# A change to a kernel

A Trainium2 kernel in raw Bass. Each change is traced through the code before it is run; then its result is given, and at the end why.

## The inputs

From the reference program:

~~~python
D_MODEL = 1024
BATCH = 1
SEQ = 256
DEPTH = 2
DEC_BATCH = 8
DEC_SEQ = 4
PAST_LEN = 2048
PAGE_SIZE = 128
N_MIXERS = 2
N_MLSTM_LAYERS = (DEPTH + 1) // 2
N_NSA_LAYERS = DEPTH // 2
NORM_EPS = 1e-6
M_HEADS = 8
M_DK = D_MODEL // 16
M_DV = D_MODEL // M_HEADS
M_CHUNK = 64
M_PROJ = 2 * M_HEADS * M_DK + 2 * M_HEADS * M_DV + 2 * M_HEADS
A_HEADS = 16
A_KV = 4
A_REP = A_HEADS // A_KV
A_DH = D_MODEL // A_HEADS
ROT_DIM = A_DH // 4
ROPE_THETA = 500000.0
CMP_STRIDE = 16
CMP_LEN = 2 * CMP_STRIDE
CMP_HID = A_DH
SEL_BLK = 64
N_SEL = 16
WINDOW = 512
SEL_QBLK = 64
WIN_QBLK = 128
A_QW = A_HEADS * A_DH
A_KVW = 3 * 2 * A_KV * A_DH
A_PROJ = A_QW + A_KVW + 3 * A_HEADS
ATTN_SCALE = A_DH ** -0.5
P_HEADS = 8
P_NKEYS = 128
P_EXPERTS = P_NKEYS * P_NKEYS
P_QDIM = 256
P_TOPK = 16
P_TOK_BLK = 256
kernel_name = 'hybrid_mlstm_nsa_peer_step'
~~~

The reference program's inputs, by name, type and shape:

~~~text
x_prompt: float32 [1, 256, 1024]
x_sample: float32 [8, 4, 1024]
cache_cmp_kv: float32 [1, 160, 128, 2, 4, 64]
cache_sel_kv: float32 [1, 160, 128, 2, 4, 64]
state_win_kv: float32 [1, 8, 512, 2, 4, 64]
state_C: float32 [1, 8, 8, 64, 128]
state_n: float32 [1, 8, 8, 64]
state_m: float32 [1, 8, 8]
page_table: int32 [8, 16]
norm_mix: float32 [2, 1024]
norm_ffn: float32 [2, 1024]
norm_final: float32 [1024]
mlstm_w_in: float32 [1, 1024, 3088]
mlstm_b_i: float32 [1, 8]
mlstm_b_f: float32 [1, 8]
mlstm_head_norm: float32 [1, 1024]
mlstm_w_out: float32 [1, 1024, 1024]
nsa_w_in: float32 [1, 1024, 2608]
nsa_b_gate: float32 [1, 16, 3]
nsa_cmp_w1: float32 [1, 2, 32, 64, 64]
nsa_cmp_b1: float32 [1, 2, 64]
nsa_cmp_w2: float32 [1, 2, 64, 64]
nsa_w_out: float32 [1, 1024, 1024]
peer_w_q: float32 [2, 1024, 2048]
peer_sub_keys: float32 [2, 8, 2, 128, 128]
peer_u: float32 [2, 16384, 1024]
peer_v: float32 [2, 16384, 1024]
~~~

## The kernel

This version passes the check below. Parts that the changes do not touch are left out, as marked.

~~~python
from contextlib import ExitStack
import numpy as np
import concourse.bass as bass
from concourse import mybir
F32 = mybir.dt.float32
I32 = mybir.dt.int32
U32 = mybir.dt.uint32
ALU = mybir.AluOpType
ACT = mybir.ActivationFunctionType
AX = mybir.AxisListType
P = 128
D = 1024
DC = D // P
SEQ = 256
DEC_B, DEC_S = 8, 4
NDEC = DEC_B * DEC_S
NTOK = SEQ + NDEC
TILES = [(0, 128), (128, 128), (256, NDEC)]
NT = len(TILES)
# ... lines 20 to 23 left out
AH, AG, AR, ADH = 16, 4, 4, 64
ROT = ADH // 4
CSTR, CLEN = 16, 32
SBLK, NSEL = 64, 16
WIN = 512
PAST, PAGE = 2048, 128
NPAGE = PAST // PAGE
PH, PK, PTOP = 8, 128, 16
AQW, AKVW = AH * ADH, 6 * AG * ADH
def constants():
    at, cols = {}, []
    def put(name, a):
        a = np.asarray(a, np.float32)
        full = np.zeros((P, int(np.prod(a.shape[1:]))), np.float32)
# ... lines 38 to 55 left out
    put("iota16", np.tile(np.arange(PTOP), (P, 1)))
    half = ROT // 2
# ... lines 58 to 79 left out
class Chain:
    def __init__(self, engine, sem):
        self.engine, self.sem, self.n = engine, sem, 0
    def __call__(self, instruction):
        self.n += 1
        instruction.then_inc(self.sem, 1)
        self.engine.wait_ge(self.sem, self.n)
class Stage:
    def __init__(self, nc, name):
        self.nc, self.name, self.sems, self.stack = nc, name, [], ExitStack()
    def __enter__(self):
        return self
    def sb(self, name, shape, dt=F32):
        return self.stack.enter_context(self.nc.sbuf_tensor(f"{self.name}_{name}", shape, dt))
    def ps(self, name, shape, dt=F32):
        return self.stack.enter_context(self.nc.psum_tensor(f"{self.name}_{name}", shape, dt))
    def sem(self, name):
        s = self.nc.alloc_semaphore(f"{self.name}_{name}")
        self.sems.append(s)
        return s
    def __exit__(self, *exc):
        self.stack.close()
        if exc[0] is None:
# ... lines 103 to 105 left out
def view(tile, name, rows=None):
    at, shape = CONST_AT[name]
    n = int(np.prod(shape[1:]))
    a = tile[0:(rows or shape[0]), at:at + n]
    if len(shape) == 3:
        a = a.rearrange("p (a b) -> p a b", a=shape[1])
# ... lines 112 to 118 stand in the diff
        ss = st.sb("ss", [P, 3 * NT])
        tr = [st.ps(f"tr{i}", [P, 4, P]) for i in range(4)]
        vec = st.sem("vec")
# ... lines 122 to 125 left out
        copied = st.sem("copied")
        groups = [(t, g) for t in range(NT) for g in range(DC // 4)]
        with nc.Block() as block:
            @block.vector
            def _(dve):
                step = Chain(dve, vec)
# ... lines 132 to 136 left out
                dve.wait_ge(gain_in, 16)
                for t, (_, n) in enumerate(TILES):
                    dve.wait_ge(root_ready, t + 1)
                    step(dve.reciprocal(ss[0:n, 2 * NT + t:2 * NT + t + 1], ss[0:n, t:t + 1]))
                    dve.scalar_tensor_tensor(out=h[0:n, t, :], in0=M.x[0:n, t, :],
                                             scalar=ss[0:n, 2 * NT + t:2 * NT + t + 1], in1=gain_b[0:n, :],
# ... lines 143 to 148 stand in the diff
                    if k >= 4:
                        pe.wait_ge(copied, k - 3)
                    for c in range(4):
                        mm = pe.transpose(tr[k % 4][:, c, 0:n], h[0:n, t, (4 * g + c) * P:(4 * g + c + 1) * P],
                                          M.ident[0:n, 0:n])
                    mm.then_inc(turned, 1)
            @block.scalar
            def _(act):
# ... lines 157 to 162 stand in the diff
                    act.activation(M.h_T[:, 4 * g:4 * g + 4, t0:t0 + n], tr[k % 4][:, :, 0:n],
                                   ACT.Copy).then_inc(copied, 1)
def turn_stage(nc, name, M, src):
    with Stage(nc, name) as st:
        tr = [st.ps(f"tr{i}", [P, 4, P]) for i in range(4)]
        turned = st.sem("turned")
        copied = st.sem("copied")
        groups = [(t, g) for t in range(NT) for g in range(DC // 4)]
        with nc.Block() as block:
            @block.tensor
            def _(pe):
                for k, (t, g) in enumerate(groups):
                    n = TILES[t][1]
                    if k >= 4:
                        pe.wait_ge(copied, k - 3)
# ... lines 178 to 182 left out
            def _(act):
                for k, (t, g) in enumerate(groups):
                    t0, n = TILES[t]
                    act.wait_ge(turned, k + 1)
                    act.activation(M.h_T[:, 4 * g:4 * g + 4, t0:t0 + n], tr[k % 4][:, :, 0:n],
                                   ACT.Copy).then_inc(copied, 1)
WB = 512
WRING = 3
def project_stage(nc, name, M, weight, jobs, gain=None, turn=None, loads=None):
    w_view = weight.rearrange("(c p) n -> p c n", p=P)
    with Stage(nc, name) as st:
        w = st.sb("w", [P, WRING, DC, WB])
        gain_b = st.sb("gain", [P, D]) if gain is not None else None
        w_in = [st.sem(f"w_in{i}") for i in range(WRING)]
        gain_in = st.sem("gain_in")
# ... lines 198 to 200 left out
        with nc.Block() as block:
            @block.sync
            def _(sp):
                if gain is not None:
                    sp.dma_start(gain_b[:], gain.partition_broadcast(P)).then_inc(gain_in, 16)
                for j in range(min(WRING, len(jobs))):
                    load(sp, j)
# ... lines 208 to 212 left out
        summed = st.sem("summed")
        stored = st.sem("stored")
# ... lines 215 to 219 left out
        with nc.Block() as block:
            @block.sync
            def _(sp):
                for j in range(WRING, len(jobs)):
                    sp.wait_ge(summed, ends[j - WRING])
                    load(sp, j)
            if loads is not None:
                @block.gpsimd
                def _(pool):
                    loads(pool)
            @block.tensor
            def _(pe):
                for q, (j, k) in enumerate(outs):
                    _, n, kind, _ = jobs[j]
                    pe.wait_ge(w_in[j % WRING], 16 * (j // WRING + 1))
                    if q >= 8:
                        pe.wait_ge(stored, q - 7)
# ... lines 237 to 244 left out
                    mm.then_inc(summed, 1)
            if jobs[0][2] == "add":
                @block.vector
                def _(dve):
                    for q, (j, k) in enumerate(outs):
                        col, n, _, _ = jobs[j]
                        nt = TILES[k][1]
                        dve.wait_ge(summed, q + 1)
                        dve.tensor_tensor(M.x[0:nt, k, col:col + n], acc[q % 8][0:nt, 0:n],
                                          M.x[0:nt, k, col:col + n], ALU.add).then_inc(stored, 1)
            else:
                @block.scalar
                def _(act):
                    for q, (j, k) in enumerate(outs):
                        _, n, kind, dst = jobs[j]
                        place, func, scale = dst(k)
                        act.wait_ge(summed, q + 1)
# ... lines 262 to 266 left out
                        act.activation(place, src, func, scale=scale).then_inc(stored, 1)
def add_jobs():
    return [(c, WB, "add", None) for c in range(0, D, WB)]
def mlstm_stage(nc, M, I, O):
    with Stage(nc, "mx") as outer:
# ... lines 272 to 275 left out
        gates = outer.sb("gates", [P, NT, 2 * MH])
# ... lines 277 to 287 left out
            def _(dve):
                dve.memset(v[:, :, :, MDV:VW], 1.0).then_inc(zeroed, 1)
                dve.memset(gates[:], 0.0).then_inc(zeroed, 1)
                dve.wait_ge(zeroed, 2)
# ... lines 292 to 320 left out
        with Stage(nc, "mr") as st:
# ... lines 322 to 354 left out
            vec, sca, ten = st.sem("vec"), st.sem("sca"), st.sem("ten")
# ... lines 356 to 359 left out
            scored, weighed, probs = st.sem("scored"), st.sem("weighed"), st.sem("probs")
            summed, carried, joined = st.sem("summed"), st.sem("carried"), st.sem("joined")
            ms_ready, rt_ready = st.sem("ms_ready"), st.sem("rt_ready")
            out_done, prep = st.sem("out_done"), st.sem("prep")
            pooled, spread, gained, kws_ready = (st.sem(n) for n in ("pooled", "spread", "gained", "kws_ready"))
# ... lines 365 to 675 left out
NPC = SEQ // CSTR - 1
# ... lines 677 to 680 left out
class Compressor:
    def __init__(self, nc, st, n, key_out, value_out):
# ... lines 683 to 688 left out
        self.second = st.sb("second", [ADH, 2, AG, P])
# ... lines 690 to 694 left out
        self.ps_k = ps_out[:, 0:2 * P].rearrange("p (a n) -> p a n", a=2)
# ... lines 696 to 699 left out
        self.copied = [st.sem("copied_act"), st.sem("copied_dve")]
# ... lines 701 to 723 left out
    def turn(self, pe, b, k):
# ... lines 725 to 728 left out
        pe.wait_ge(self.copied[k % 2], (GK // 2) * b + k // 2 + 1)
# ... lines 730 to 733 left out
    def product(self, pe, b, k):
        n, e, c, kk = self.n, k // 8, (k // 4) % 2, k % 4
        pe.wait_ge(self.copied[k % 2], (GK // 2) * b + k // 2 + 2)
# ... lines 737 to 769 left out
    def copy(self, engine, b, k):
        n = self.n
        engine.wait_ge(self.turned, GK * b + k + 1)
        engine.wait_ge(self.multiplied, GK * b + k + 1)
        for l in range(2):
            for g2 in range(2):
                dst = self.sub_T[ADH * l:ADH * l + ADH, k % 4].rearrange("p (a g) n -> p a g n", g=2)[:, :, g2, 0:n]
                src = self.tr[k % 2][ADH * g2:ADH * g2 + ADH, 2 * l:2 * l + 2, 0:n]
                ins = engine.activation(dst, src, ACT.Copy) if k % 2 == 0 else engine.tensor_copy(dst, src)
        ins.then_inc(self.copied[k % 2], 1)
    def split(self, act, b, c):
# ... lines 781 to 783 left out
        act.activation(self.second[:, c, :, 0:n], self.ps_h[c][ADH:P, :, 0:n], ACT.Copy).then_inc(self.second_ready, 1)
# ... lines 785 to 790 left out
    def store(self, act, b, c):
        n = self.n
        act.wait_ge(self.out_mm, 2 * b + c + 3)
        if c == 0:
            act.activation(self.key_out(b), self.ps_k[:, :, 0:n - 1], ACT.Copy).then_inc(self.out_cp, 1)
        else:
            act.activation(self.value_out(b), self.ps_v[0:n - 1], ACT.Copy).then_inc(self.out_cp, 1)
# ... lines 798 to 825 left out
COLS = [P, P, P // 4]
NCOL = sum(COLS)
def top16(dve, vec, values, work, top, index, groups):
    n0 = vec[1]
    steps = (
        lambda k: dve.max(top[k][:, 0:8], values[k]),
        lambda k: dve.max_index(index[k][:, 0:8], top[k][:, 0:8], values[k]),
        lambda k: dve.match_replace(work[k], top[k][:, 0:8], values[k], NEG),
        lambda k: dve.max(top[k][:, 8:16], work[k]),
        lambda k: dve.max_index(index[k][:, 8:16], top[k][:, 8:16], work[k]),
    )
    for s, make in enumerate(steps):
        for k in range(groups):
            if s:
# ... lines 840 to 848 stand in the diff
        keys = st.sb("keys", [P, HH, P])
        w_in = [st.sem(f"w_in{i}") for i in range(NJ)]
        gain_b = st.sb("gain", [P, D])
        keys_in, gain_in = st.sem("keys_in"), st.sem("gain_in")
        with nc.Block() as block:
            @block.sync
# ... lines 855 to 889 stand in the diff
                def project(q):
                    j, c = q // 4, q % 4
                    pe.wait_ge(w_in[j], 16)
                    if q >= 4:
                        pe.wait_ge(stored, q - 3)
# ... lines 895 to 897 left out
                    mm.then_inc(summed, 1)
                def scores(j):
                    pe.wait_ge(stored, 4 * j + 4)
                    pe.wait_ge(keys_copied, NJ)
                    if j:
                        pe.wait_ge(copied, 2 * j)
                    for t in range(2):
                        for c in range(4):
                            mm = pe.matmul(ps_s[t][:, c, :], q_T[:, 4 * j + c, t * P:(t + 1) * P],
                                           keys_T[:, 4 * j + c, :], start=True, stop=True)
# ... lines 908 to 924 stand in the diff
                    for c in range(4):
                        mm = pe.matmul(ps_k[0][NDEC * j:NDEC * j + NDEC, c, :], q_T[:, 4 * j + c, SEQ:NTOK],
                                       keys_T[:, 4 * j + c, :], start=True, stop=True)
                mm.then_inc(scored, 1)
            @block.scalar
            def _(act):
                def store(q):
                    act.wait_ge(summed, q + 1)
                    act.activation(q_T[:, q, :], acc[q % 4][:, 0:NTOK], ACT.Copy).then_inc(stored, 1)
                def copy_scores(j):
                    if j >= 2:
                        act.wait_ge(ranked, j - 1)
                    for t in range(2 if j < NJ else 1):
# ... lines 938 to 1025 stand in the diff
        idx = outer.sb("idx", [P, NCOL], U32)
        gate = outer.sb("gate", [P, NCOL])
        cleared = outer.sem("cleared")
        with nc.Block() as block:
            @block.gpsimd
# ... lines 1031 to 1039 stand in the diff
    BLOCKS = [COLS[t] // (BEATS * GRP) for t in range(NT)]
    with Stage(nc, name) as st:
        u = st.sb("u", [P, 2 * GRP, D])
        vrow = st.sb("vrow", [P, 2 * GRP, D])
        cur_u = st.sb("cur_u", [P, 2, GRP], U32)
        cur_v = st.sb("cur_v", [P, 2, GRP], U32)
        cur_row = st.sb("cur_row", [P, 2], U32)
# ... lines 1047 to 1051 left out
        acc = st.ps("acc", [P, 2, 512])
# ... lines 1053 to 1059 left out
        if side is not None:
            half_idx, cmp_kT, cmp_v = side
# ... lines 1062 to 1065 left out
            comp.ident = M.ident
        def blocks(engine, block_of, start=None, end=None):
            for t in range(NT):
                if start is not None:
# ... lines 1070 to 1072 left out
                if t < NT - 1:
                    with engine.Fori(max(1, 4 * t), 4 * t + 4) as b:
                        block_of(b, t, True, True)
                else:
# ... lines 1077 to 1082 stand in the diff
                def _(sp):
                    comp.load_weights(sp, I)
            @block.gpsimd
            def _(pool):
# ... lines 1087 to 1096 left out
                def block_of(b, t, live, prev):
                    for beat in range(BEATS):
                        s = beat % 2
                        for cur, ready, free, table, ring, landed in (
# ... lines 1101 to 1104 left out
                            pool.tensor_copy(cur[:, s, :], idx[:, bass.ds((BEATS * b + beat) * GRP, GRP)]
                                             ).then_inc(ready, 1)
                            pool.wait_ge(dotted, 1)
                            pool.wait_ge(ready, BEATS * b + beat + 1)
                            for k in range(GRP):
# ... lines 1110 to 1115 stand in the diff
                            load_half(0, b + 1, GK * b + GK // 2)
                if comp is not None:
                    pool.indirect_dma_start(comp.rows[:, 0, :], None, cache,
# ... lines 1119 to 1121 left out
                if comp is not None:
                    pool.wait_ge(comp.rows_in[0], 16 * (DEC_B + 1))
            @block.vector
            def _(dve):
                dve.memset(zero[:], 0.0).then_inc(zeroed, 1)
                dve.nop().then_inc(dotted, 2)
                if comp is not None:
                    comp.start_dve(dve)
                def block_of(b, t, live, prev):
                    for beat in range(BEATS):
                        s = beat % 2
                        dve.wait_ge(u_in[s], (BEATS // 2 * b + beat // 2 + 1) * (16 * GRP))
                        for k in range(GRP):
                            row = u[:, s * GRP + k, :]
                            ins = dve.tensor_tensor_reduce(row, row, h[:, t, :], 1.0, 0.0, ALU.mult, ALU.add,
                                                           dot[:, s, k:k + 1])
                        ins.then_inc(dotted, 1)
# ... lines 1139 to 1144 stand in the diff
                    n = TILES[t][1]
                    dve.wait_ge(closed, t + 1)
                    dve.tensor_tensor(M.x[0:n, t, :].rearrange("p (a b) -> p a b", a=2), acc[0:n],
# ... lines 1148 to 1150 left out
            def _(act):
                if comp is not None:
                    comp.start_act(act)
                def block_of(b, t, live, prev):
                    base = M.ident if t < 2 else M.c("stack32")
                    n = TILES[t][1]
                    for beat in range(BEATS):
                        s = beat % 2
                        act.wait_ge(dotted, BEATS * b + beat + 3)
                        act.activation(gelu[:, s, :], dot[:, s, :], ACT.Gelu).then_inc(gelu_ready, 1)
                        act.wait_ge(w_ready, BEATS * b + beat + 1)
                        act.wait_ge(applied, BEATS * b + beat + 1)
# ... lines 1163 to 1168 stand in the diff
            @block.tensor
            def _(pe):
                pe.wait_ge(zeroed, 1)
                if comp is not None:
# ... lines 1173 to 1204 left out
def nsa_stage(nc, M, I, O, quarter_idx, cmp_kT, cmp_v):
    o_dec = nc.dram_tensor("o_dec_scratch", [3, NDEC, D], F32, kind="Internal").ap()
    with Stage(nc, "na") as outer:
        q = outer.sb("q", [P, NT, D])
        kv = outer.sb("kv", [P, NT, 3, 2, GD])
        gate = outer.sb("gate", [P, NT, AH, 3])
# ... lines 1211 to 1242 left out
                    def _(sp):
                        for i in range(ring.slots):
                            ring.load(sp, i)
# ... lines 1246 to 1248 left out
def rotate_stage(nc, M, I, O, q, kv, gate, q_T, k_T):
    with Stage(nc, "rt") as st:
# ... lines 1251 to 1253 left out
        loaded, vec = st.sem("loaded"), st.sem("vec")
        biased, gated, rotated = st.sem("biased"), st.sem("gated"), st.sem("rotated")
        turned, copied, out_done = st.sem("turned"), st.sem("copied"), st.sem("out_done")
        half = ROT // 2
# ... lines 1258 to 1260 left out
        with nc.Block() as block:
            @block.scalar
            def _(act):
                act.dma_start(b_gate[:], I["nsa_b_gate"][0].partition_broadcast(P)).then_inc(loaded, 16)
                for t, (_, n) in enumerate(TILES):
                    act.wait_ge(biased, t + 1)
                    act.activation(gate[0:n, t], gate[0:n, t], ACT.Sigmoid).then_inc(gated, 1)
                for t, (t0, n) in enumerate(TILES):
                    for k in range(3):
# ... lines 1270 to 1272 left out
                        act.activation(dst, tr[(3 * t + k) % 4][:, :, 0:n], ACT.Copy,
                                       scale=ADH ** -0.5 if k < 2 else 1.0).then_inc(copied, 1)
            @block.vector
            def _(dve):
# ... lines 1277 to 1280 left out
                for t, (_, n) in enumerate(TILES):
                    places = [qh[0:n, t]] + [kvh[0:n, t, br, 0] for br in range(3)]
                    n0 = step.n
                    for i, x in enumerate(places):
                        heads = x.shape[1]
                        full = [n, heads, half]
# ... lines 1287 to 1338 left out
        comp.ident = M.ident
        with nc.Block() as block:
            @block.sync
            def _(sp):
                comp.load_weights(sp, I)
                rows = O["cmp_p"][0, 0].rearrange("(n e l) c g d -> n e (l c g d)", e=2, l=HALF_L)
                for e in range(2):
                    sp.dma_start(comp.rows[0:n, e, :], rows[:, e]).then_inc(comp.rows_in[e], 16)
            @block.tensor
            def _(pe):
                pe.wait_ge(comp.weights_in, 16 * comp.LOADS)
                for b, beat in [(0, beat) for beat in range(BEATS)] + [(1, beat) for beat in range(3)]:
                    comp.pe_before(pe, b, beat, b == 0, b == 1)
                    comp.pe_after(pe, b, beat, b == 0, b == 1)
            @block.scalar
            def _(act):
                comp.start_act(act)
                for b, beat in [(0, beat) for beat in range(BEATS)] + [(1, beat) for beat in range(3)]:
                    comp.act_after(act, b, beat, b == 0, b == 1)
            @block.vector
            def _(dve):
                comp.start_dve(dve)
                for b, beat in [(0, beat) for beat in range(BEATS)] + [(1, beat) for beat in range(3)]:
                    comp.dve_after(dve, b, beat, b == 0, b == 1)
def prompt_stage(nc, M, q, kv, gate, q_T, k_T, pcmp_kT, pcmp_v):
    units = [(br, t, g) for t in range(2) for br in (1, 2) for g in range(AG)]
    with Stage(nc, "pa") as st:
        nmax = st.sb("nmax", [P, 2, AR])
        total = st.sb("total", [P, 4, AR])
        share = st.sb("share", [P, 2, 2, AR])
# ... lines 1369 to 1373 left out
        part = st.sb("part", [P, 2, AR, ADH])
# ... lines 1375 to 1377 left out
        vec = st.sem("vec")
# ... lines 1379 to 1381 left out
        scored, maxed, expd, turned, copied, summed, stored = (st.sem(n) for n in (
            "scored", "maxed", "expd", "turned", "copied", "summed", "stored"))
# ... lines 1384 to 1543 left out
        vec, blk_ready, scored, maxed, expd, normed, turned, copied, summed, o_ready, saved, cleared = (
            st.sem(n) for n in names)
        with nc.Block() as block:
            @block.gpsimd
            def _(pool):
                pool.memset(q_blk[:], 0.0).then_inc(cleared, 1)
                pool.memset(p[:], 0.0).then_inc(cleared, 1)
                for i in range(ring.slots):
                    ring.load(pool, i)
# ... lines 1553 to 1574 left out
            def _(act):
                for u in range(4):
                    act.wait_ge(maxed, u + 1)
                    act.activation(p[:, u % 2, 0:N_CMP], ps_s[u % 2][:, 0:N_CMP], ACT.Exp, bias=small[:, u, 0:1],
                                   accum_out=small[:, u, 1:2]).then_inc(expd, 1)
                    act.wait_ge(turned, u + 1)
                    act.activation(p_T[:, u % 2, :], ps_t[u % 2][:], ACT.Copy).then_inc(copied, 1)
# ... lines 1582 to 1624 left out
            def _(sp):
                for u in range(4):
                    sp.wait_ge(o_ready, u + 1)
                    for b2 in range(2):
                        b = 2 * u + b2
                        sp.dma_start(o_out[DEC_S * b:DEC_S * (b + 1)].rearrange("s (h d) -> h s d", h=AH),
                                     o[64 * b2:64 * b2 + 64, u, :]).then_inc(saved, 16)
                sp.wait_ge(saved, 16 * 8)
class Ring:
    def __init__(self, nc, st, tokens, parts, slots, load):
        self.nc, self.parts, self.slots, self.load_item = nc, parts, slots, load
        self.items = [(u, e, b2) for u in range(DEC_B // 2) for e in range(parts) for b2 in range(2)]
        self.rows = st.sb("rows", [P, slots, tokens * 2 * GD])
        self.landed = [st.sem(f"landed{i}") for i in range(slots)]
        self.used = st.sem("used")
        self.tiles = self.rows[:].rearrange("p s (l c g) -> p s l c g", l=tokens, c=2)
# ... lines 1641 to 1652 left out
def decode_stage(nc, M, name, q_T, cmp_kT, q_blk, new_kT, new_v, tiles, o_out, block_mask, ring):
    QUADS = tiles // 4
    NK = tiles * P
    with Stage(nc, name) as st:
# ... lines 1657 to 1667 left out
        vec = st.sem("vec")
        copied = [st.sem("copied_act"), st.sem("copied_dve")]
        turned, scored, masked, maxed, expd, expd_old = (st.sem(n) for n in (
            "turned", "scored", "masked", "maxed", "expd", "expd_old"))
        e_turned, e_copied, summed, o_ready, saved, multiplied = (st.sem(n) for n in (
            "e_turned", "e_copied", "summed", "o_ready", "saved", "multiplied"))
        PART = tiles // ring.parts
# ... lines 1675 to 1683 left out
            def _(pool):
                for i in range(ring.slots, len(ring.items)):
                    ring.load(pool, i)
# ... lines 1687 to 1766 left out
            def copy_keys(engine, e):
                engine.wait_ge(turned, e + 1)
                if e >= 3:
                    engine.wait_ge(multiplied, e - 2)
                if e % 2 == 0:
                    engine.activation(kt[:, e % 3], tr[e % 3][:], ACT.Copy).then_inc(copied[0], 1)
                else:
                    engine.tensor_copy(kt[:, e % 3], tr[e % 3][:]).then_inc(copied[1], 1)
# ... lines 1775 to 1856 left out
            def _(sp):
                for u in range(4):
                    sp.wait_ge(o_ready, u + 1)
                    for b2 in range(2):
                        b = 2 * u + b2
                        sp.dma_start(o_out[DEC_S * b:DEC_S * (b + 1)].rearrange("s (h d) -> h s d", h=AH),
                                     o[64 * b2:64 * b2 + 64, u, :]).then_inc(saved, 16)
                sp.wait_ge(saved, 16 * 8)
# ... lines 1865 to 1867 left out
        loaded, vec = st.sem("loaded"), st.sem("vec")
        with nc.Block() as block:
            @block.sync
            def _(sp):
                sp.dma_start(parts[:].rearrange("p b h d -> p b (h d)"), o_dec.rearrange("b t d -> t b d")
                             ).then_inc(loaded, 16)
# ... lines 1874 to 1884 left out
    def __init__(self, nc, stack):
        self.x = stack.enter_context(nc.sbuf_tensor("x", [P, NT, D], F32))
        self.h_T = stack.enter_context(nc.sbuf_tensor("h_T", [P, DC, NTOK], F32))
        self.const = stack.enter_context(nc.sbuf_tensor("const", [P, CONST.shape[1]], F32))
        self.ident = view(self.const, "ident")
    def c(self, name, rows=None):
        return view(self.const, name, rows)
# ... lines 1892 to 1897 left out
        pages_in, pages_ready, rows_ready, vec = (st.sem(n) for n in ("pages_in", "pages_ready", "rows_ready", "vec"))
# ... lines 1899 to 1917 left out
            def _(act):
                with nc.allow_non_contiguous_dma(reason="128 page numbers"):
                    act.dma_start(pages[:], I["page_table"].rearrange("b k -> k b")).then_inc(pages_in, 16)
            @block.tensor
            def _(pe):
                pe.wait_ge(pages_ready, 1)
                pe.wait_ge(loaded, 48)
                pe.matmul(ps_rows[:], M.c("page_rep"), pages_f[:], start=True, stop=True).then_inc(rows_ready, 1)
            @block.sync
            def _(sp):
                sp.dma_start(M.x[:, 0:2, :], I["x_prompt"][0].rearrange("(t p) d -> p t d", p=P)).then_inc(loaded, 16)
                sp.wait_ge(cleared, 1)
                sp.dma_start(M.x[0:NDEC, 2, :], I["x_sample"].rearrange("b s d -> (b s) d")).then_inc(loaded, 16)
                sp.dma_start(M.const[:], I["const"]).then_inc(loaded, 16)
                sp.wait_ge(loaded, 48)
def final_stage(nc, M, I, O):
    with Stage(nc, "fi") as st:
        gain_b = st.sb("gain", [P, D])
# ... lines 1936 to 1938 left out
        gain_in, vec, mean_ready, root_ready, y_ready, saved = (
            st.sem(n) for n in ("gain_in", "vec", "mean_ready", "root_ready", "y_ready", "saved"))
        with nc.Block() as block:
            @block.sync
            def _(sp):
                sp.dma_start(gain_b[:], I["norm_final"].partition_broadcast(P)).then_inc(gain_in, 16)
                for t, (t0, n) in enumerate(TILES):
                    sp.wait_ge(y_ready, t + 1)
                    out = O["y_p"][0, t0:t0 + n] if t < 2 else O["y_s"].rearrange("b s d -> (b s) d")
                    sp.dma_start(out, y[0:n, t, :]).then_inc(saved, 16)
                sp.wait_ge(saved, 16 * NT)
            @block.scalar
            def _(act):
                for t, (_, n) in enumerate(TILES):
                    act.wait_ge(mean_ready, t + 1)
                    act.activation(ss[0:n, 0, t:t + 1], ss[0:n, 1, t:t + 1], ACT.Sqrt).then_inc(root_ready, 1)
# ... lines 1955 to 1970 left out
        M = Memory(nc, stack)
# ... lines 1972 to 1994 left out
    arrays, I, O = {}, {}, {}
# ... lines 1996 to 1998 left out
        I[name] = nc.dram_tensor(f"in_{name}_dram", a.shape, mybir.dt.from_np(a.dtype), kind="ExternalInput").ap()
# ... lines 2000 to 2004 left out
~~~

## The check

Each version is built for the chip and then run in the instruction-level simulator with its race detector on. The run must end, and the outputs must be finite and agree with the reference within bounds. A version can fail by a data race, a semaphore race, a deadlock, NaN or inf, wrong values, a read of memory that it has not written, or a refusal by the build. The simulator fills memory that was never written with NaN and refuses most reads of bytes that still belong to an earlier tile.

## Change 1, to the kernel above

~~~diff
--- before.py
+++ after.py
@@ -112,7 +112,7 @@
     if len(shape) == 4:
         a = a.rearrange("p (a b c) -> p a b c", a=shape[1], b=shape[2])
     return a
-def norm_stage(nc, name, M, gain_b, gain_in, keep=None):
+def norm_stage(nc, name, M, gain_b, gain_in, keep=None, pe_first=None, act_first=None):
     with Stage(nc, name) as st:
         h = keep if keep is not None else st.sb("h", [P, NT, D])
         sq = st.sb("sq", [P, 2, D])
@@ -143,6 +143,8 @@
                                              op0=ALU.mult, op1=ALU.mult).then_inc(h_ready, 1)
             @block.tensor
             def _(pe):
+                if pe_first is not None:
+                    pe_first(pe)
                 for k, (t, g) in enumerate(groups):
                     n = TILES[t][1]
                     pe.wait_ge(h_ready, t + 1)
@@ -157,6 +159,8 @@
                 for t, (_, n) in enumerate(TILES):
                     act.wait_ge(mean_ready, t + 1)
                     act.activation(ss[0:n, t:t + 1], ss[0:n, NT + t:NT + t + 1], ACT.Sqrt).then_inc(root_ready, 1)
+                if act_first is not None:
+                    act_first(act)
                 for k, (t, g) in enumerate(groups):
                     t0, n = TILES[t]
                     act.wait_ge(turned, k + 1)
@@ -840,9 +844,103 @@
                 dve.wait_ge(vec[0], n0 + (s - 1) * groups + k + 1)
             make(k).then_inc(vec[0], 1)
     vec[1] = n0 + len(steps) * groups
-def route_stage(nc, name, M, I, layer, h, idx, gate):
-    HH = 2 * PH
-    NJ = HH // 4
+HH = 2 * PH
+NJ = HH // 4
+class Ranker:
+    def __init__(self, st, M, idx, gate, in_route):
+        self.idx, self.gate, self.in_route = idx, gate, in_route
+        self.iota = M.c("iota16")
+        self.sc = st.sb("sc", [P, 2, 8, P])
+        self.work = st.sb("work", [P, 8, P])
+        self.v = st.sb("v", [P, 8, PTOP])
+        self.ix = st.sb("ix", [P, 8, PTOP], U32)
+        self.ixf = st.sb("ixf", [P, 2, 8, PTOP])
+        self.cand = st.sb("cand", [P, 4, PTOP * PTOP])
+        self.cwork = st.sb("cwork", [P, 4, PTOP * PTOP])
+        self.vals = st.sb("vals", [P, 4, PTOP])
+        self.ci = st.sb("ci", [P, 4, PTOP], U32)
+        self.half = st.sb("half", [P, 2, 4, PTOP], U32)
+        self.halff = st.sb("halff", [P, 2, 4, PTOP])
+        self.hot = st.sb("hot", [P, 2, 4, PTOP, PTOP])
+        self.part = st.sb("part", [P, 2, 4, PTOP])
+        self.gt = st.sb("gt", [P, 2, 4, PTOP])
+        self.tot = st.sb("tot", [P, 2, 4])
+        self.copied, self.ranked = st.sem("copied"), st.sem("ranked")
+        self.shifted, self.expd = st.sem("shifted"), st.sem("expd")
+        self.halved, self.placed = st.sem("halved"), st.sem("placed")
+        self.vec = [st.sem("vecs"), 0]
+        self.pooled = Chain(None, st.sem("pooled"))
+    def step(self, dve, ins):
+        self.vec[1] += 1
+        ins.then_inc(self.vec[0], 1)
+        dve.wait_ge(self.vec[0], self.vec[1])
+    def rank(self, dve, j):
+        n = 4 if j < NJ else 2
+        vec, v, ix, cand = self.vec, self.v, self.ix, self.cand
+        def step(ins):
+            self.step(dve, ins)
+        dve.wait_ge(self.copied, 2 * j + 2 if j < NJ else 2 * NJ + 1)
+        top16(dve, vec, [self.sc[:, j % 2, k, :] for k in range(2 * n)], [self.work[:, k, :] for k in range(2 * n)],
+              [v[:, k, :] for k in range(2 * n)], [ix[:, k, :] for k in range(2 * n)], 2 * n)
+        dve.wait_ge(vec[0], vec[1])
+        if j >= 2:
+            dve.wait_ge(self.placed, j - 1)
+        step(dve.tensor_copy(self.ixf[:, j % 2, 0:2 * n], ix[:, 0:2 * n]))
+        dve.nop().then_inc(self.ranked, 1)
+        vv = v[:, 0:2 * n].rearrange("p (h s) k -> p h s k", s=2)
+        full = [P, n, PTOP, PTOP]
+        step(dve.tensor_tensor(cand[:, 0:n].rearrange("p h (a b) -> p h a b", a=PTOP),
+                               vv[:, :, 0, :, None].to_broadcast(full),
+                               vv[:, :, 1, None, :].to_broadcast(full), ALU.add))
+        top16(dve, vec, [cand[:, k, :] for k in range(n)], [self.cwork[:, k, :] for k in range(n)],
+              [self.vals[:, k, :] for k in range(n)], [self.ci[:, k, :] for k in range(n)], n)
+        dve.wait_ge(vec[0], vec[1])
+        dve.tensor_tensor(self.gt[:, j % 2, 0:n], self.vals[:, 0:n], self.vals[:, 0:n, 0:1].to_broadcast([P, n, PTOP]),
+                          ALU.subtract).then_inc(self.shifted, 1)
+        step(dve.tensor_scalar(self.half[:, 0, 0:n], self.ci[:, 0:n], 4, None, ALU.logical_shift_right))
+        step(dve.tensor_scalar(self.half[:, 1, 0:n], self.ci[:, 0:n], PTOP - 1, None, ALU.bitwise_and))
+        step(dve.tensor_copy(self.halff[:, :, 0:n], self.half[:, :, 0:n]))
+        if j:
+            dve.wait_ge(self.placed, j)
+        for s in range(2):
+            dve.tensor_tensor(self.hot[:, s, 0:n], self.halff[:, s, 0:n, :, None].to_broadcast(full),
+                              self.iota[:, None, None, :].to_broadcast(full), ALU.is_equal).then_inc(self.halved, 1)
+        dve.wait_ge(self.halved, 2 * j + 2)
+    def softmax(self, act, j):
+        act.wait_ge(self.shifted, j + 1)
+        n = 4 if j < NJ else 2
+        act.activation(self.gt[:, j % 2, 0:n], self.gt[:, j % 2, 0:n], ACT.Exp).then_inc(self.expd, 1)
+    def gates(self, dve, j):
+        n = 4 if j < NJ else 2
+        e = self.gt[:, j % 2, 0:n]
+        dve.wait_ge(self.expd, j + 1)
+        self.step(dve, dve.tensor_reduce(self.tot[:, 0, 0:n], e, AX.X, ALU.add))
+        self.step(dve, dve.reciprocal(self.tot[:, 1, 0:n], self.tot[:, 0, 0:n]))
+        share = self.tot[:, 1, 0:n, None].to_broadcast([P, n, PTOP])
+        for t in range(n // 2):
+            c0 = t * P + 2 * PTOP * j if j < NJ else SEQ
+            self.step(dve, dve.tensor_tensor(self.gate[:, c0:c0 + 2 * PTOP].rearrange("p (h k) -> p h k", h=2),
+                                             e[:, 2 * t:2 * t + 2], share[:, 2 * t:2 * t + 2], ALU.mult))
+    def place(self, pool, j):
+        self.pooled.engine = pool
+        step, hot, part = self.pooled, self.hot, self.part
+        n = 4 if j < NJ else 2
+        iv = self.ixf[:, j % 2, 0:2 * n].rearrange("p (h s) k -> p h s k", s=2)
+        pool.wait_ge(self.halved, 2 * j + 2)
+        for s in range(2):
+            step(pool.tensor_tensor(hot[:, s, 0:n], hot[:, s, 0:n],
+                                    iv[:, :, s, None, :].to_broadcast([P, n, PTOP, PTOP]), ALU.mult))
+            for k in (8, 4, 2):
+                step(pool.tensor_tensor(hot[:, s, 0:n, :, 0:k], hot[:, s, 0:n, :, 0:k], hot[:, s, 0:n, :, k:2 * k],
+                                        ALU.add))
+            step(pool.tensor_tensor(part[:, s, 0:n], hot[:, s, 0:n, :, 0], hot[:, s, 0:n, :, 1], ALU.add))
+        for t in range(n // 2):
+            c0 = t * P + 2 * PTOP * j if j < NJ else SEQ
+            first, second = (part[:, s, 2 * t:2 * t + 2].rearrange("p h k -> p (h k)") for s in range(2))
+            step(pool.scalar_tensor_tensor(out=self.idx[:, c0:c0 + 2 * PTOP], in0=first, scalar=float(PK),
+                                           in1=second, op0=ALU.mult, op1=ALU.add))
+        pool.nop().then_inc(self.placed, 1)
+def route_stage(nc, name, M, I, layer, h, ranker):
     w_view = I["peer_w_q"][layer].rearrange("(c p) n -> p c n", p=P)
     with Stage(nc, name) as st:
         w = st.sb("w", [P, NJ, DC, WB])
@@ -855,35 +953,32 @@
             def _(sp):
                 sp.dma_start(gain_b[:], I["norm_ffn"][layer].partition_broadcast(P)).then_inc(gain_in, 16)
                 for j in range(NJ):
-                    if j == 1:
+                    if j == 0:
                         sp.dma_start(keys[:], I["peer_sub_keys"][layer].rearrange("h s k d -> k (h s) d")
                                      ).then_inc(keys_in, 16)
                     sp.dma_start(w[:, j], w_view[:, :, j * WB:(j + 1) * WB]).then_inc(w_in[j], 16)
-        norm_stage(nc, name + "n", M, gain_b, gain_in, keep=h)
+        keys_T = st.sb("keys_T", [P, HH, P])
+        ps_k = [st.ps(f"ps_k{i}", [P, 4, P]) for i in range(2)]
+        keys_turned, keys_copied = st.sem("keys_turned"), st.sem("keys_copied")
+        def turn_keys(pe):
+            pe.wait_ge(keys_in, 16)
+            for k in range(NJ):
+                if k >= 2:
+                    pe.wait_ge(keys_copied, k - 1)
+                for c in range(4):
+                    mm = pe.transpose(ps_k[k % 2][:, c, :], keys[:, 4 * k + c, :], M.ident)
+                mm.then_inc(keys_turned, 1)
+        def copy_keys(act):
+            for k in range(NJ):
+                act.wait_ge(keys_turned, k + 1)
+                act.activation(keys_T[:, 4 * k:4 * k + 4, :], ps_k[k % 2][:], ACT.Copy).then_inc(keys_copied, 1)
+        norm_stage(nc, name + "n", M, gain_b, gain_in, keep=h, pe_first=turn_keys, act_first=copy_keys)
         q_T = st.sb("q_T", [P, HH, NTOK])
-        keys_T = st.sb("keys_T", [P, HH, P])
-        sc = st.sb("sc", [P, 2, 8, P])
-        work = st.sb("work", [P, 8, P])
-        v = st.sb("v", [P, 8, PTOP])
-        ix = st.sb("ix", [P, 8, PTOP], U32)
-        ixf = st.sb("ixf", [P, 8, PTOP])
-        cand = st.sb("cand", [P, 4, PTOP * PTOP])
-        cwork = st.sb("cwork", [P, 4, PTOP * PTOP])
-        vals = st.sb("vals", [P, 4, PTOP])
-        ci = st.sb("ci", [P, 4, PTOP], U32)
-        half = st.sb("half", [P, 2, 4, PTOP], U32)
-        halff = st.sb("halff", [P, 2, 4, PTOP])
-        hot = st.sb("hot", [P, 4, PTOP, PTOP])
-        part = st.sb("part", [P, 2, 4, PTOP])
-        gt = st.sb("gt", [P, 2, 4, PTOP])
-        tot = st.sb("tot", [P, 2, 4])
+        sc, copied, ranked, expd = ranker.sc, ranker.copied, ranker.ranked, ranker.expd
         acc = [st.ps(f"acc{i}", [P, 512]) for i in range(4)]
-        ps_k = [st.ps(f"ps_k{i}", [P, 4, P]) for i in range(2)]
         ps_s = [st.ps(f"ps_s{i}", [P, 4, P]) for i in range(2)]
-        summed, stored, keys_turned, keys_copied = (st.sem(n) for n in ("summed", "stored", "keys_turned", "keys_copied"))
-        scored, copied, shifted, expd, ranked = (st.sem(n) for n in ("scored", "copied", "shifted", "expd", "ranked"))
-        vecs, packed = st.sem("vecs"), st.sem("packed")
-        iota = M.c("iota16")
+        summed, stored = st.sem("summed"), st.sem("stored")
+        scored, packed = st.sem("scored"), st.sem("packed")
         with nc.Block() as block:
             @block.tensor
             def _(pe):
@@ -908,17 +1003,11 @@
                         mm.then_inc(scored, 1)
                 for q in range(4):
                     project(q)
-                pe.wait_ge(keys_in, 16)
-                for k in range(NJ):
-                    if k >= 2:
-                        pe.wait_ge(keys_copied, k - 1)
-                    for c in range(4):
-                        mm = pe.transpose(ps_k[k % 2][:, c, :], keys[:, 4 * k + c, :], M.ident)
-                    mm.then_inc(keys_turned, 1)
                 for j in range(1, NJ):
-                    project(4 * j)
+                    if j > 1:
+                        project(4 * j)
                     scores(j - 1)
-                    for c in range(1, 4):
+                    for c in range(1 if j > 1 else 0, 4):
                         project(4 * j + c)
                 scores(NJ - 1)
                 for j in range(NJ):
@@ -938,88 +1027,34 @@
                         act.wait_ge(scored, 2 * j + t + 1)
                         src = ps_s[t] if j < NJ else ps_k[0]
                         act.activation(sc[:, j % 2, 4 * t:4 * t + 4, :], src[:], ACT.Copy).then_inc(copied, 1)
-                def softmax(j):
-                    act.wait_ge(shifted, j + 1)
-                    n = 4 if j < NJ else 2
-                    act.activation(gt[:, j % 2, 0:n], gt[:, j % 2, 0:n], ACT.Exp).then_inc(expd, 1)
                 for q in range(4):
                     store(q)
-                for k in range(NJ):
-                    act.wait_ge(keys_turned, k + 1)
-                    act.activation(keys_T[:, 4 * k:4 * k + 4, :], ps_k[k % 2][:], ACT.Copy).then_inc(keys_copied, 1)
                 for j in range(1, NJ):
-                    store(4 * j)
+                    if j > 1:
+                        store(4 * j)
                     copy_scores(j - 1)
-                    for c in range(1, 4):
+                    for c in range(1 if j > 1 else 0, 4):
                         store(4 * j + c)
-                    softmax(j - 1)
+                    ranker.softmax(act, j - 1)
                 copy_scores(NJ - 1)
                 copy_scores(NJ)
                 for j in range(1, 4):
                     ins = act.activation(h[NDEC * j:NDEC * j + NDEC, 2, :], h[0:NDEC, 2, :], ACT.Copy)
                 ins.then_inc(packed, 1)
-                softmax(NJ - 1)
-                softmax(NJ)
+                for j in range(NJ - 1, ranker.in_route):
+                    ranker.softmax(act, j)
+            @block.gpsimd
+            def _(pool):
+                for j in range(ranker.in_route):
+                    ranker.place(pool, j)
             @block.vector
             def _(dve):
-                vec = [vecs, 0]
-                def step(ins):
-                    vec[1] += 1
-                    ins.then_inc(vecs, 1)
-                    dve.wait_ge(vecs, vec[1])
-                def gates(j):
-                    n = 4 if j < NJ else 2
-                    e = gt[:, j % 2, 0:n]
-                    dve.wait_ge(expd, j + 1)
-                    step(dve.tensor_reduce(tot[:, 0, 0:n], e, AX.X, ALU.add))
-                    step(dve.reciprocal(tot[:, 1, 0:n], tot[:, 0, 0:n]))
-                    share = tot[:, 1, 0:n, None].to_broadcast([P, n, PTOP])
-                    if j < NJ:
-                        for t in range(2):
-                            c0 = t * P + 2 * PTOP * j
-                            dve.tensor_tensor(gate[:, c0:c0 + 2 * PTOP].rearrange("p (h k) -> p h k", h=2),
-                                              e[:, 2 * t:2 * t + 2], share[:, 2 * t:2 * t + 2], ALU.mult
-                                              ).then_inc(vecs, 1)
-                            vec[1] += 1
-                    else:
-                        step(dve.tensor_tensor(gate[:, SEQ:NCOL].rearrange("p (h k) -> p h k", h=2), e, share,
-                                               ALU.mult))
-                for j in range(NJ + 1):
-                    n = 4 if j < NJ else 2
-                    dve.wait_ge(copied, 2 * j + 2 if j < NJ else 2 * NJ + 1)
-                    top16(dve, vec, [sc[:, j % 2, k, :] for k in range(2 * n)], [work[:, k, :] for k in range(2 * n)],
-                          [v[:, k, :] for k in range(2 * n)], [ix[:, k, :] for k in range(2 * n)], 2 * n)
-                    dve.wait_ge(vecs, vec[1])
-                    step(dve.tensor_copy(ixf[:, 0:2 * n], ix[:, 0:2 * n]))
-                    dve.nop().then_inc(ranked, 1)
-                    vv = v[:, 0:2 * n].rearrange("p (h s) k -> p h s k", s=2)
-                    iv = ixf[:, 0:2 * n].rearrange("p (h s) k -> p h s k", s=2)
-                    full = [P, n, PTOP, PTOP]
-                    step(dve.tensor_tensor(cand[:, 0:n].rearrange("p h (a b) -> p h a b", a=PTOP),
-                                           vv[:, :, 0, :, None].to_broadcast(full),
-                                           vv[:, :, 1, None, :].to_broadcast(full), ALU.add))
-                    top16(dve, vec, [cand[:, k, :] for k in range(n)], [cwork[:, k, :] for k in range(n)],
-                          [vals[:, k, :] for k in range(n)], [ci[:, k, :] for k in range(n)], n)
-                    dve.wait_ge(vecs, vec[1])
-                    dve.tensor_tensor(gt[:, j % 2, 0:n], vals[:, 0:n], vals[:, 0:n, 0:1].to_broadcast([P, n, PTOP]),
-                                      ALU.subtract).then_inc(shifted, 1)
-                    step(dve.tensor_scalar(half[:, 0, 0:n], ci[:, 0:n], 4, None, ALU.logical_shift_right))
-                    step(dve.tensor_scalar(half[:, 1, 0:n], ci[:, 0:n], PTOP - 1, None, ALU.bitwise_and))
-                    step(dve.tensor_copy(halff[:, :, 0:n], half[:, :, 0:n]))
-                    for s in range(2):
-                        step(dve.tensor_tensor(hot[:, 0:n], halff[:, s, 0:n, :, None].to_broadcast(full),
-                                               iota[:, None, None, :].to_broadcast(full), ALU.is_equal))
-                        step(dve.tensor_tensor(hot[:, 0:n], hot[:, 0:n], iv[:, :, s, None, :].to_broadcast(full),
-                                               ALU.mult))
-                        step(dve.tensor_reduce(part[:, s, 0:n], hot[:, 0:n], AX.X, ALU.add))
-                    for t in range(n // 2):
-                        c0 = t * P + 2 * PTOP * j if j < NJ else SEQ
-                        first, second = (part[:, s, 2 * t:2 * t + 2].rearrange("p h k -> p (h k)") for s in range(2))
-                        step(dve.scalar_tensor_tensor(out=idx[:, c0:c0 + 2 * PTOP], in0=first, scalar=float(PK),
-                                                      in1=second, op0=ALU.mult, op1=ALU.add))
+                for j in range(ranker.in_route):
+                    ranker.rank(dve, j)
                     if j:
-                        gates(j - 1)
-                gates(NJ)
+                        ranker.gates(dve, j - 1)
+                if ranker.in_route > NJ:
+                    ranker.gates(dve, NJ)
 def peer_stage(nc, name, M, I, layer, side=None):
     with Stage(nc, name) as outer:
         h = outer.sb("h", [P, NT, D])
@@ -1031,9 +1066,15 @@
             def _(pool):
                 pool.memset(h[:, NT - 1, :], 0.0).then_inc(cleared, 1)
                 pool.wait_ge(cleared, 1)
-        route_stage(nc, name + "r", M, I, layer, h, idx, gate)
-        gather_stage(nc, name + "g", M, I, layer, h, idx, gate, side)
-def gather_stage(nc, name, M, I, layer, h, idx, gate, side):
+        with Stage(nc, name + "k") as rank_stage:
+            late = side is None
+            ranker = Ranker(rank_stage, M, idx, gate, NJ - 1 if late else NJ + 1)
+            route_stage(nc, name + "r", M, I, layer, h, ranker)
+            if late:
+                gather_stage(nc, name + "g", M, I, layer, h, idx, gate, side, ranker)
+        if not late:
+            gather_stage(nc, name + "g", M, I, layer, h, idx, gate, side, None)
+def gather_stage(nc, name, M, I, layer, h, idx, gate, side, ranker):
     u_table = I["peer_u"].rearrange("l e d -> (l e) d")
     v_table = I["peer_v"].rearrange("l e d -> (l e) d")
     off = layer * PK * PK * D
@@ -1077,6 +1118,8 @@
                     block_of(2 * BLOCKS[0], t, False, True)
                 if end is not None:
                     end(t)
+        def is_first(b):
+            return isinstance(b, int) and b == 0
         with nc.Block() as block:
             if comp is not None:
                 @block.sync
@@ -1110,6 +1153,8 @@
                                 pool.indirect_dma_start(ring[:, s * GRP + k, :], None, table,
                                                         bass.IndirectOffsetOnAxis(ap=cur[:, s, k:k + 1], axis=0),
                                                         element_offset=off).then_inc(landed[s], 16)
+                        if ranker is not None and is_first(b) and beat in (4, 7):
+                            ranker.place(pool, NJ - 1 if beat == 4 else NJ)
                         if comp is not None and live and beat == 1:
                             load_half(1, b, GK * b + 1)
                         if comp is not None and live and beat == 5:
@@ -1139,6 +1184,14 @@
                         dve.wait_ge(gelu_ready, BEATS * b + beat + 1)
                         dve.tensor_tensor(w[:, s, :], gelu[:, s, :], gate[:, bass.ds((BEATS * b + beat) * GRP, GRP)],
                                           ALU.mult).then_inc(w_ready, 1)
+                        if ranker is not None and is_first(b):
+                            if beat == 1:
+                                ranker.rank(dve, NJ - 1)
+                            if beat == 4:
+                                ranker.gates(dve, NJ - 1)
+                                ranker.rank(dve, NJ)
+                            if beat == 7:
+                                ranker.gates(dve, NJ)
                         if comp is not None:
                             comp.dve_after(dve, b, beat, live, prev)
                 def end(t):
@@ -1163,6 +1216,8 @@
                         for k in range(GRP):
                             ins = act.activation(diag[:, s * GRP + k, 0:n], base, ACT.Copy, scale=w[:, s, k:k + 1])
                         ins.then_inc(diag_ready, 1)
+                        if ranker is not None and is_first(b) and beat in (3, 6):
+                            ranker.softmax(act, NJ - 1 if beat == 3 else NJ)
                         if comp is not None:
                             comp.act_after(act, b, beat, live, prev)
                 blocks(act, block_of)
~~~

### Trace

1. Inventory, in diff order.
   - `norm_stage`: two hooks. `pe_first` runs before the transposes and `act_first` runs after the `Sqrt` loop.
   - `Ranker`: owns `sc`, `work`, `v`, `ix`, `ixf`, `cand`, `hot`, `gt`, `tot` and others, plus semaphores `copied`, `ranked`, `shifted`, `expd`, `halved`, `placed`, `vecs`, `pooled`. It has methods `rank`, `softmax`, `gates`, `place`.
   - `route_stage`: the keys load moves to j == 0, key transposes move into the norm, and project/store order changes for j = 1. Pool runs `place`, and Vector runs `rank` and `gates` for `range(ranker.in_route)`.
   - `peer_stage`: `late = side is None`; `in_route` is `NJ - 1` when late, else `NJ + 1`.
   - `gather_stage`: in static block 0, Pool, Vector and Scalar get the remaining ranker calls at chosen beats.

2. Norm hooks. PE transposes four key groups into `ps_k[k % 2]`. At k = 2 it waits `keys_copied >= 1`, and at k = 3 it waits for 2. Scalar reaches `copy_keys` after the square roots, which depend on Vector's means and not on PE. Could this be a cycle? No: the Vector work for h does not wait on `turned`. Both queues then enter the ordinary loop. `keys_T` and `ps_k` are created before the norm and outlive it. PSUM holds four printed `tr` tiles and two `ps_k`, six banks, then 4 + 2 + 2 = 8 in route.

3. Order at j = 1. PE issues project 0..3, scores(0), project 4..7. Scalar does store 0..3, copy_scores(0), store 4..7. `scores(0)` waits `stored >= 4` and `keys_copied >= 4`, both met without project(4). At j = 2, project(8) precedes scores(1) and store(8) precedes copy_scores(1). The orders match, and project(4) waits `stored >= 1`. Closed by those counts.

4. Vector to Pool handoff. `rank(j)` gives `halved` two increments and waits for `2*j + 2`, and `place(j)` waits the same number. Could `rank(j + 1)` overwrite `hot` while Pool reads it? `if j: dve.wait_ge(self.placed, j)` precedes the write. `ixf` has two slots, and `rank(2)` waits `placed >= 1` before rewriting slot 0. The increment of `placed` is on a nop, but each Pool operation before it goes through `Chain` and waits for completion, so the nop's early firing, which the Trainium skill's PSUM page warns about, cannot expose unfinished work. The same-engine read-after-write hazards on Vector are covered by `step`; the independent top16 groups wait for their predecessors.

5. The Pool additions. The tree adds 8, 4 and 2 columns in place, then sums columns 0 and 1 into `part`. For k = 8 it writes 0:8 and reads 0:8 and 8:16; k = 4 and 2 follow, leaving two columns. All operands are SBUF, so the PSUM prohibition for GpSimd is not touched. The index is a small integer below 16384, exact in fp32.

6. Late path across stages. `rank_stage` encloses route and gather, so `sc` stays allocated. Route copies scores 0..4. copy_scores(3) waits `ranked >= 2` and copy_scores(4) waits `ranked >= 3`. In route `rank` runs for 0, 1, 2, giving `ranked` = 3. Both pass. Slots `sc[:, 1]` and `sc[:, 0]` hold groups 3 and 4 for gather.

7. Is block 0 of gather a cycle? Vector `rank(3)` is at beat 1. Scalar `softmax(3)` is at beat 3. Pool `place(3)` is at beat 4. Vector `gates(3)` then `rank(4)` are at beat 4. `rank(4)` needs `placed >= 4`; Pool reaches place(3) after issuing beat 4's gathers, for which the slots of beat 2 are what must be free by the two-slot rings. Vector has left beat 2 by then. Scalar softmax(4) at beat 6 needs `shifted` 5, Pool place(4) at beat 7 needs `halved` 10, and Vector gates(4) at beat 7 needs `expd` 5. Each producer lies earlier, subject to the unprinted free waits. The late index columns start at 96, used in block 3, after block 0.

8. Gate columns, traced by call. `gates(j)` for j < NJ writes `c0 = t * P + 32 * j`, 32 columns for t = 0 and 1. Needed j are 0, 1, 2, 3 and 4.
   - Not late, `in_route` = 5: loop j = 0..4 gives gates 0, 1, 2, 3; `if ranker.in_route > NJ` (5 > 4) gives gates 4. Complete.
   - Late, `in_route` = 3: j = 0 ranks only; j = 1 ranks and calls gates(0); j = 2 ranks and calls gates(1). The tail test, 3 > 4, is false.
   - Gather then calls `gates(NJ - 1)` = gates(3) at beat 4 and `gates(NJ)` = gates(4) at beat 7.

9. Who calls gates(2)? Scalar does run softmax(2): its j = 3 loop trip calls `ranker.softmax(act, j - 1)`, and `expd` reaches 3. Vector has no `gates(2)` anywhere in the added lines, and old unprinted lines cannot call a class this diff introduces. So `gate[:, 64:96]` and `gate[:, 192:224]` have no writer in the late layer. Then `rank(4)` reuses `gt[:, 0, 0:2]` and half of group 2's exponentials are lost. Later waits do not notice: `expd >= 4` is met anyway, since softmax(3) makes it 4.

10. First read of the hole. Vector computes `w = gelu * gate[:, bass.ds((BEATS * b + beat) * GRP, GRP)]`. With `COLS[2]` = 32 and one block of 8 beats, GRP is 4, so block 2, beat 0 reads columns 64..67. The `gate` tile is created anew in this `peer_stage` with no memset on it; the gpsimd clear touches only `h`. The read is certain on every schedule. What do the bytes hold? They lie in space used by previous stages (attention and the other peer stage), so they belong to an earlier tensor.

11. Does any call have `side` None? The calls are left out. The `late` branch, the default value, and a compressor that only precedes the single NSA layer indicate one peer call without it.

12. Space. The ranker adds about 33 KiB to gather, whose rings are 32 KiB each for `u` and `vrow`, beside 12 KiB for each of x and h, and 9 KiB for h_T. The printed sum stays well below 208 KiB.

13. Weighing. Steps 2 to 7 and 12 close. Step 9 is certain: group 2's gates are never formed in the late layer. By the stated simulator behaviour, reading bytes left from an earlier tile is refused at block 2, ahead of any comparison; NaN is the nearest alternative, then stale finite values. The forecast is a read of unwritten memory.

Verdict before the run: it reads memory that it has not written, or goes out of bounds (chance of passing: 4 in 100).

### Result

The version was refused by the build.

~~~text
ValueError: I-2317: Engine Pool is invalid for TensorScalarPtr instruction. Must be DVE. A scalar_tensor_tensor runs only on the Vector engine (DVE), and the compiler refuses the program. Use nc.vector.scalar_tensor_tensor
  line 1072, in peer_stage: route_stage(nc, name + "r", M, I, layer, h, ranker)
  line 1046, in route_stage: @block.gpsimd
  line 1049, in _: ranker.place(pool, j)
  line 940, in place: step(pool.scalar_tensor_tensor(out=self.idx[:, c0:c0 + 2 * PTOP], in0=first, scalar=float(PK),
~~~

## Trying a fix

The build says that `scalar_tensor_tensor` on Pool becomes a TensorScalarPtr instruction, which must be on DVE; the instruction is in `place`, called by route's Pool block. The change moved the join `128 * first + second` from Vector to Pool with the same operation. A repair that keeps the join on Pool must supply one that Pool may run. Scaling the s = 0 halves of `ixf` on Vector in `rank`, before the handoff, leaves Pool only a `tensor_tensor` ADD and keeps the placement there. The printed lines show no other such call on Pool. Step 9's hole is separate: with `in_route` = 3, `gates(2)` is never called, because the tail tests `in_route > NJ`. The tail must form the gates of the last group that route ranked, `in_route - 1`, in both cases.

~~~diff
--- before.py
+++ after.py
@@ -887,4 +887,6 @@
             dve.wait_ge(self.placed, j - 1)
         step(dve.tensor_copy(self.ixf[:, j % 2, 0:2 * n], ix[:, 0:2 * n]))
+        first = self.ixf[:, j % 2, 0:2 * n].rearrange("p (h s) k -> p h s k", s=2)[:, :, 0, :]
+        step(dve.tensor_scalar(first, first, float(PK), None, ALU.mult))
         dve.nop().then_inc(self.ranked, 1)
         vv = v[:, 0:2 * n].rearrange("p (h s) k -> p h s k", s=2)
@@ -938,6 +940,5 @@
             c0 = t * P + 2 * PTOP * j if j < NJ else SEQ
             first, second = (part[:, s, 2 * t:2 * t + 2].rearrange("p h k -> p (h k)") for s in range(2))
-            step(pool.scalar_tensor_tensor(out=self.idx[:, c0:c0 + 2 * PTOP], in0=first, scalar=float(PK),
-                                           in1=second, op0=ALU.mult, op1=ALU.add))
+            step(pool.tensor_tensor(self.idx[:, c0:c0 + 2 * PTOP], first, second, ALU.add))
         pool.nop().then_inc(self.placed, 1)
 def route_stage(nc, name, M, I, layer, h, ranker):
@@ -1054,6 +1055,5 @@
                     if j:
                         ranker.gates(dve, j - 1)
-                if ranker.in_route > NJ:
-                    ranker.gates(dve, NJ)
+                ranker.gates(dve, ranker.in_route - 1)
 def peer_stage(nc, name, M, I, layer, side=None):
     with Stage(nc, name) as outer:
~~~

Pool now runs only `tensor_tensor` and a nop in `place`. The scaled values are at most 127 * 128, exact in fp32, and `step` completes the scaling before `halved` releases Pool. The tail calls `gates(4)` or `gates(2)`; Scalar's `softmax(2)` needs only `shifted` 3, so the wait ends. The remaining risks are a float to U32 add on Pool, left-out waits in gather, and a race that the refusal hid. Passing is likely. Chance of passing: 82 in 100.

The patched version was refused by the build.

~~~text
AssertionError: tensor_tensor on nc.gpsimd: an integer add needs in0, in1 and out of one dtype, got dt.float32, dt.float32 and dt.uint32 (neuron-cc: NCC_EBIR028 "Integer TensorTensor operation add requires matching dtypes for all operands"); convert first, or use nc.vector.tensor_tensor
  line 1072, in peer_stage: route_stage(nc, name + "r", M, I, layer, h, ranker)
  line 1047, in route_stage: @block.gpsimd
  line 1050, in _: ranker.place(pool, j)
  line 942, in place: step(pool.tensor_tensor(self.idx[:, c0:c0 + 2 * PTOP], first, second, ALU.add))
~~~

### A second try, on top of the first

The TensorScalarPtr refusal is gone, and the first patch fell short: the build now stops at its replacement. The message names an add on `nc.gpsimd` with `in0` and `in1` float32 and `out` uint32, and it asks for one dtype. The operands are the two `part` views, F32 by default, while `idx` is allocated as U32, so the patch joined and converted in one instruction. A repair that keeps the add on Pool must separate the two. The sum can be formed in `first`, whose columns nobody reads again before the next group rewrites them, and `tensor_copy` can then convert it into `idx`. Both go through `Chain`, so the copy starts after the sum is complete. The tree's adds in `place` use float32 throughout, and the products have a float32 output, so neither needs a change.

~~~diff
--- before.py
+++ after.py
@@ -940,5 +940,6 @@
             c0 = t * P + 2 * PTOP * j if j < NJ else SEQ
             first, second = (part[:, s, 2 * t:2 * t + 2].rearrange("p h k -> p (h k)") for s in range(2))
-            step(pool.tensor_tensor(self.idx[:, c0:c0 + 2 * PTOP], first, second, ALU.add))
+            step(pool.tensor_tensor(first, first, second, ALU.add))
+            step(pool.tensor_copy(self.idx[:, c0:c0 + 2 * PTOP], first))
         pool.nop().then_inc(self.placed, 1)
 def route_stage(nc, name, M, I, layer, h, ranker):
~~~

The add is now float32 in all operands, and each sum is an integer below 16384, so the conversion to U32 is exact whatever the rounding. `pooled` counts both instructions, and the nop on `placed` still follows the last wait. The copy with a dtype change on Pool is the new form at risk. A race or a wait cycle among the left-out lines of gather could also show, since neither build reached the simulator. Chance of passing: 82 in 100.

The patched version passed the check.

The check accepts the patched version, which was not run on a chip. The patch cures the build's refusal: Pool still places the indices, through float32 sums and a conversion. It gives up doing the scaling there, which Vector now does once per group. One add over all of `part` before the loop over `t` would also serve. The `gates` hunk was not tested alone, so the run does not prove it needed.

## Why change 1 failed

The operation had been `dve.scalar_tensor_tensor`, and the Vector engine both accepted the fused form and wrote its float32 result into the U32 `idx`. On Pool the fused form met a build rule on its engine. The plain add that the first patch put in its place met a second rule, on the operands of an integer add. Each rule is known from its message, and neither depends on semaphores or values.

The missing `gates(2)` is a separate fault in the code: each group that `softmax` leaves in `gt` needs a `gates` call before `rank` reuses the slot two groups later. The build stopped short of it, and no run shows its result.

On a chip. The build refuses this version, so no program exists and nothing reaches a chip.

The trace in hindsight. Step 5, "The Pool additions", fell short. It tested the operands' memory ("All operands are SBUF") and the exactness of the index, but never asked whether Pool accepts each instruction that `place` issues, or each mix of dtypes. The diff showed the exposure: the removed line read `dve.scalar_tensor_tensor`, the added one `pool.scalar_tensor_tensor`.

Step 9's finding holds by the code: with `in_route` 3, no call forms `gates(2)`, and the patched version adds that call. Step 13 ranked it first, although a build refusal precedes any run, and counted step 5 among the steps that close.

Step 7 left the beat placement "subject to the unprinted free waits". The patched version keeps those beats and passes, so the check found no deadlock in them.

To carry over. When work moves from the Vector engine to Pool, check each instruction kind and its operands' dtypes, not only their memory: `scalar_tensor_tensor` is refused on Pool, and so is a `tensor_tensor` add from float32 into uint32. Rank such a refusal ahead of any fault that needs the program to run.
